# Start-up path of the encoder kernel: broadcast of g_mix through the TensorEngine, with the opening loads reordered

A Trainium2 kernel in Tile, reviewed for correctness before it was run.

## The reference

~~~python
import math
import jax, jax.numpy as jnp
from jax import lax
import numpy as np
D_MODEL = 1024
BATCH = 1
SEQ = 1024
DEPTH = 1
CHUNK = 64
Q_BLOCK = 128
POOL_WINDOWS = (2, 4, 8, 16)
N_POOL_GROUPS = len(POOL_WINDOWS)
POOL_GROUP_DIM = D_MODEL // 8
POOL_DIM = N_POOL_GROUPS * POOL_GROUP_DIM
N_HEADS = 8
HEAD_DIM = D_MODEL // 16
V_HEAD_DIM = 2 * HEAD_DIM
QK_DIM = N_HEADS * 2 * HEAD_DIM
V_DIM = N_HEADS * V_HEAD_DIM
IN_DIM = POOL_DIM + 2 * QK_DIM + V_DIM
D_FF = 4 * D_MODEL
N_BRANCHES = 2
EPS = 1e-6
kernel_name = "hybrid_pool_diffattn_gated_encoder"
def rmsnorm(x, g):
    xf = x.astype(jnp.float32)
    y = xf * lax.rsqrt(jnp.mean(xf * xf, axis=-1, keepdims=True) + EPS)
    return (y * g.astype(jnp.float32)).astype(x.dtype)
def head_rmsnorm(x, g):
    xf = x.astype(jnp.float32)
    return xf * lax.rsqrt(jnp.mean(xf * xf, axis=-1, keepdims=True) + EPS) * g.astype(jnp.float32)
def alibi_slopes(n):
    return jnp.asarray(np.array([2.0 ** (-8.0 * (i + 1) / n) for i in range(n)], dtype=np.float32))
def pool_mixer(u, w_grp, scale):
    B, S, _ = u.shape
    uf = u.astype(jnp.float32).reshape(B, S, N_POOL_GROUPS, POOL_GROUP_DIM)
    csum = jnp.pad(jnp.cumsum(uf, axis=1), ((0, 0), (1, 0), (0, 0), (0, 0)))
    t = jnp.arange(S)
    pooled = []
    for g, w in enumerate(POOL_WINDOWS):
        lo = jnp.maximum(t + 1 - w, 0)
        win_sum = csum[:, 1:, g] - csum[:, lo, g]
        cnt = (t + 1 - lo).astype(jnp.float32)
        pooled.append(win_sum / cnt[None, :, None])
    mixed = jnp.stack(pooled, axis=2) - uf
    y = jnp.einsum('bsgc,gcd->bsgd', mixed, w_grp.astype(jnp.float32))
    return (y.reshape(B, S, POOL_DIM) * scale.astype(jnp.float32)).astype(u.dtype)
def diff_attention(q, k, v, g_q, g_k, lam, g_sub, lambda_init):
    B, S = q.shape[0], q.shape[1]
    qn = head_rmsnorm(q, g_q) * (HEAD_DIM ** -0.5)
    kn = head_rmsnorm(k, g_k)
    vf = v.astype(jnp.float32)
    lam = lam.astype(jnp.float32)
    slopes = alibi_slopes(N_HEADS)
    pos = jnp.arange(S)
    key_chunk = pos // CHUNK
    nb = S // Q_BLOCK
    q_blocks = qn.reshape(B, nb, Q_BLOCK, N_HEADS, 2, HEAD_DIM).transpose(1, 0, 2, 3, 4, 5)
    q_pos = pos.reshape(nb, Q_BLOCK)
    neg = jnp.finfo(jnp.float32).min
    def block(args):
        qblk, qp = args
        s = jnp.einsum('bqhid,bkhid->bihqk', qblk, kn)
        dist = jnp.abs(qp[:, None] - pos[None, :]).astype(jnp.float32)
        bias = -slopes[:, None, None] * dist
        allowed = key_chunk[None, :] <= (qp // CHUNK)[:, None]
        s = jnp.where(allowed, s + bias, neg)
        p = jax.nn.softmax(s, axis=-1)
        a = p[:, 0] - lam * p[:, 1]
        return jnp.einsum('bhqk,bkhe->bqhe', a, vf)
    o = lax.map(block, (q_blocks, q_pos))
    o = o.transpose(1, 0, 2, 3, 4).reshape(B, S, N_HEADS, V_HEAD_DIM)
    o = head_rmsnorm(o, g_sub) * (1.0 - lambda_init)
    return o.reshape(B, S, V_DIM).astype(v.dtype)
def setup_inputs(seed: int = 0) -> dict:
    key = jax.random.key(seed)
    ks = jax.random.split(key, 20)
    f32 = jnp.float32
    def nrm(k, shape, fan_in):
        return jax.random.normal(k, shape, f32) * (fan_in ** -0.5)
    def gain(k, shape):
        return 1.0 + 0.05 * jax.random.normal(k, shape, f32)
    return {
        "x": jax.random.normal(ks[0], (BATCH, SEQ, D_MODEL), f32),
        "g_mix": gain(ks[1], (DEPTH, D_MODEL)),
        "w_in": nrm(ks[2], (DEPTH, D_MODEL, IN_DIM), D_MODEL),
        "w_pool_grp": nrm(ks[3], (DEPTH, N_POOL_GROUPS, POOL_GROUP_DIM, POOL_GROUP_DIM), POOL_GROUP_DIM),
        "pool_scale": gain(ks[4], (DEPTH, POOL_DIM)),
        "g_q": gain(ks[5], (DEPTH, HEAD_DIM)),
        "g_k": gain(ks[6], (DEPTH, HEAD_DIM)),
        "lambda_qk": 0.1 * jax.random.normal(ks[7], (DEPTH, 4, HEAD_DIM), f32),
        "g_sub": gain(ks[8], (DEPTH, V_HEAD_DIM)),
        "w_branch_pool": nrm(ks[9], (DEPTH, POOL_DIM, D_MODEL), POOL_DIM),
        "w_branch_attn": nrm(ks[10], (DEPTH, V_DIM, D_MODEL), V_DIM),
        "w_gate": nrm(ks[11], (DEPTH, D_MODEL, N_BRANCHES * D_MODEL), D_MODEL),
        "b_gate": 0.01 * jax.random.normal(ks[12], (DEPTH, N_BRANCHES * D_MODEL), f32),
        "w_out": nrm(ks[13], (DEPTH, D_MODEL, D_MODEL), D_MODEL),
        "g_ffn": gain(ks[14], (DEPTH, D_MODEL)),
        "w_up": nrm(ks[15], (DEPTH, D_MODEL, D_FF), D_MODEL),
        "w_down": nrm(ks[16], (DEPTH, D_FF, D_MODEL), D_FF),
    }
def reference(x, g_mix, w_in, w_pool_grp, pool_scale, g_q, g_k, lambda_qk, g_sub,
              w_branch_pool, w_branch_attn, w_gate, b_gate, w_out, g_ffn, w_up, w_down):
    B, S, _ = x.shape
    for l in range(DEPTH):
        lambda_init = 0.8 - 0.6 * math.exp(-0.3 * l)
        h = rmsnorm(x, g_mix[l])
        z = h @ w_in[l]
        u_pool = z[..., :POOL_DIM]
        q = z[..., POOL_DIM:POOL_DIM + QK_DIM].reshape(B, S, N_HEADS, 2, HEAD_DIM)
        k = z[..., POOL_DIM + QK_DIM:POOL_DIM + 2 * QK_DIM].reshape(B, S, N_HEADS, 2, HEAD_DIM)
        v = z[..., POOL_DIM + 2 * QK_DIM:].reshape(B, S, N_HEADS, V_HEAD_DIM)
        y_pool = pool_mixer(u_pool, w_pool_grp[l], pool_scale[l])
        lq = lambda_qk[l].astype(jnp.float32)
        lam = jnp.exp(jnp.sum(lq[0] * lq[1])) - jnp.exp(jnp.sum(lq[2] * lq[3])) + lambda_init
        y_attn = diff_attention(q, k, v, g_q[l], g_k[l], lam, g_sub[l], lambda_init)
        gates = jax.nn.sigmoid(h @ w_gate[l] + b_gate[l])
        merged = (gates[..., :D_MODEL] * (y_pool @ w_branch_pool[l])
                  + gates[..., D_MODEL:] * (y_attn @ w_branch_attn[l]))
        x = x + merged @ w_out[l]
        h2 = rmsnorm(x, g_ffn[l])
        x = x + jnp.square(jax.nn.relu(h2 @ w_up[l])) @ w_down[l]
    return x
_drawn_inputs = setup_inputs
def setup_inputs(seed=0):
    import zlib
    import numpy as np
    out = dict(_drawn_inputs(seed))
    spreads = {}
    factors = {'pool_scale': 2.671, 'g_q': 2.828, 'g_k': 2.782, 'g_sub': 2.739, 'b_gate': 8.0}
    for name, (base, spread) in spreads.items():
        noise = np.random.default_rng([zlib.crc32(name.encode()), seed]).standard_normal(out[name].shape)
        drawn = base * np.exp(spread * noise) if base else spread * noise
        out[name] = __import__('jax').numpy.asarray(drawn.astype(out[name].dtype))
    for name, factor in factors.items():
        out[name] = (out[name] * factor).astype(out[name].dtype)
    return out
~~~

## The kernel before

This version passed the check below.

Parts that the change does not touch are left out, as marked.

~~~python
from contextlib import ExitStack, contextmanager
import concourse.bass as bass
import concourse.tile as tile
from concourse import mybir
from concourse.masks import make_identity
from concourse._compat import with_exitstack
F32 = mybir.dt.float32
F32R = mybir.dt.float32r
I32 = mybir.dt.int32
AF = mybir.ActivationFunctionType
ALU = mybir.AluOpType
AX = mybir.AxisListType
PSUM = bass.MemoryType.PSUM
DRAM = bass.MemoryType.DRAM
P = 128
S = 1024
D = 1024
NT = S // P
NK = D // P
H = 8
HD = 64
POOLD = 512
WINDOWS = (2, 4, 8, 16)
EPS = 1e-6
MASKED = 1.0e30
BIG = 3.0e38
LAMBDA_INIT = 0.2
N_U, N_W, N_RAW, N_V = 11, 8, 2, 6
N_FW, N_FR, N_FO = 4, 2, 2
N_Q, N_QN = 3, 2
N_Z, N_S, N_T, N_F = 2, 2, 2, 1
N_YU = 5
N_QKVW = 8 * H
N_AHEAD_B, N_AHEAD_A = 5, 3
PREP_AT = (2, 4, 6, 8)
START = "x0 g w2u n0 w0 w1 x1 w3u p s0p s1 x2 s2p s3 x3"
NX = [-2, -1, 0, 0, 0, 1, 2, 3]
LX = [-2, -2, -2, -2, 0, 0, 1, 1]
FU = 170
N_SC = 8
FIRST_ACT = (
    "sq0 w0h w1h w2h T00h w3h w4h T02h T01h w5h w6h T03h w7h "
    "sq1 sq2 zq00 T10h T12h sq3 T11h sq4 V00h T20h lx T13h T22h T21h T23h zq01 V01h T30h T32h"
)
FIRST_DVE = (
    "hn00 hn01 w2l T00l w3l T02l T01l w6l T03l w7l rs1 hn10 hn11 rs2 zr00 gg lp zm00 T10l hn20 hn21 "
    "ls T12l rs3 T11l rs4 V00l qn00 T20l nl T13l T22l hn30 hn31 hn40 hn41 T21l T23l zr01 V01l T30l T32l"
)
FIRST_PE = "z00 tr10"
G_DIST, G_COLS = 1, 2
O = "B1 C2 H6 D3 R7 E4 F5 W-2 A0"
ORDER = [(w[0], int(w[1:])) for w in O.split()]
G_FIRST, G_Z = 9, 10
LATE = 700
N_OP, N_E1, N_E2, N_R1, N_R2 = 8, 11, 6, 4, 3
@with_exitstack
def encoder_kernel(
    ctx: ExitStack,
    tc: tile.TileContext,
    x: bass.AP,
    g_mix: bass.AP,
    w_in: bass.AP,
    w_pool_grp: bass.AP,
    pool_scale: bass.AP,
    g_q: bass.AP,
    g_k: bass.AP,
    lambda_qk: bass.AP,
    g_sub: bass.AP,
    w_branch_pool: bass.AP,
# ... lines 70 to 77 left out
):
# ... lines 79 to 83 left out
    const = ctx.enter_context(tc.tile_pool(name="const", bufs=1))
    units = ctx.enter_context(tc.tile_pool(name="units", bufs=1))
    dram = ctx.enter_context(tc.tile_pool(name="dram", bufs=1, space=DRAM))
    mix = ctx.enter_context(ExitStack())
    hp0 = [mix.enter_context(tc.tile_pool(name=f"hp0{i}", bufs=4)) for i in "ab"]
    hp1 = [mix.enter_context(tc.tile_pool(name=f"hp1{i}", bufs=4)) for i in "ab"]
    wpool = mix.enter_context(tc.tile_pool(name="wpool", bufs=1))
    rpool = mix.enter_context(tc.tile_pool(name="rpool", bufs=N_RAW))
    fp = mix.enter_context(tc.tile_pool(name="fp", bufs=1))
    attn = mix.enter_context(ExitStack())
    fq = attn.enter_context(tc.tile_pool(name="fq", bufs=1))
    up = attn.enter_context(tc.tile_pool(name="up", bufs=N_U))
    ps_z = mix.enter_context(tc.tile_pool(name="ps_z", bufs=N_Z, space=PSUM))
    ps_f = mix.enter_context(tc.tile_pool(name="ps_f", bufs=N_F, space=PSUM))
    hcount = [0, 0]
    def htile(shape, dt, name, th):
        hcount[th] += 1
        return (hp1 if th else hp0)[(hcount[th] - 1) // 4 % 2].tile(shape, dt, tag="H", name=name)
    def ut(shape, dt, name):
        return up.tile(shape, dt, tag="U", name=name)
    def raw(shape, name):
        return rpool.tile(shape, F32, tag="raw", name=name)
    def f(ap):
        return ap.bitcast(F32)
    marks = {}
    def split(hi, lo, src, lo_eng=None, key=None):
        a = nc.scalar.copy(hi, src)
        b = (lo_eng or nc.vector).tensor_tensor(lo, src, f(hi), op=ALU.subtract)
        if key:
            marks[key + "h"], marks[key + "l"] = a.ins, b.ins
        return b
    def queue_behind(ins, first):
        tc.add_manual_dep(
            ins, first.name,
            mybir.DependencyInfo(mybir.DependencyClass.NoSync, mybir.DependencyReason.DATA),
            reason="issue order",
        )
    def in_turn(keys):
        keys = keys.split()
        for a, b in zip(keys, keys[1:]):
            queue_behind(marks[b], marks[a])
    def mm3(ps, lhs_hi, lhs_lo, rhs_hi, rhs_lo, first, last, more=False):
        kw = {"skip_group_check": True} if more else {}
        nc.tensor.matmul(ps, lhs_hi, rhs_hi, start=first, stop=False, **kw)
        nc.tensor.matmul(ps, lhs_hi, rhs_lo, start=False, stop=False, **kw)
        return nc.tensor.matmul(ps, lhs_lo, rhs_hi, start=False, stop=last, **kw).ins
    def wt(shape, name):
        return wpool.tile(shape, F32R, tag="W", name=name, bufs=N_W)
    def fw_tile(shape, name):
        return wpool.tile(shape, F32R, tag="fw", name=name, bufs=N_FW)
    def fo_tile(name):
        return fp.tile([P, 576], F32, tag="fo", name=name, bufs=N_FO)
    def fr_tile(shape, name):
        return fp.tile(shape, F32, tag="fr", name=name, bufs=N_FR)
    def fu_tile(name):
        return fq.tile([P, S], F32, tag="fu", name=name)
    def load_cols2(src, c0, name, tile_fn):
# ... lines 141 to 143 left out
        for j in range(2):
            w = tile_fn([P, 2, 4, P], f"w{name}_{j}")
            split(w[:, 0], w[:, 1], rw[:, :, j * P : (j + 1) * P], nc.gpsimd)
            ws.append([w])
        return ws
    def load_rows(src, r0, c0, name, tile_fn):
# ... lines 150 to 152 left out
        for j in range(2):
            w = tile_fn([P, 2, 512], f"w{name}_{j}")
            split(w[:, 0], w[:, 1], rw[:, j, :])
            ws.append(w)
        return ws
    def proj_T(ps, ws, rhs, th, nk=NK):
# ... lines 159 to 163 left out
    def split_halves(rw, name, tile_fn):
        ts = []
        for th in range(2):
            t = tile_fn([P, 2, 512], F32R, f"{name}_{th}", th)
            split(t[:, 0, :], t[:, 1, :], rw[:, th * 512 : (th + 1) * 512])
            ts.append(t)
        return ts
    def load_split(src, r0, name, tile_fn):
        rw = raw([P, S], f"r{name}")
        loaded[name] = nc.sync.dma_start(rw, src[r0 : r0 + P, :]).ins
        return split_halves(rw, name, tile_fn)
    def y_scaled(d, rbs):
        rw = wpool.tile([P, S], F32, tag="W", name=f"ry{d}", bufs=N_W)
        nc.sync.dma_start(rw, y_dram[d * P : (d + 1) * P, :])
        n = S // len(rbs)
        for i, rb in enumerate(rbs):
            js = slice(i * n, (i + 1) * n)
            nc.sync.dma_start(rb, r_dram[d][js].partition_broadcast(P))
            nc.vector.scalar_tensor_tensor(rw[:, js], rw[:, js], gs, rb, op0=ALU.mult, op1=ALU.mult)
        return rw
    def pair(t):
        return t[:, 0, :], t[:, 1, :]
    def branch_pool(d, ws, ps_fn):
        gs_ = [gate_half(d, th) for th in range(2)]
        for th in range(2):
            ps = proj_T(ps_fn(f"bp{d}_{th}"), ws, lambda k, th: pair(ypT[k][th]), th, nk=4)
            nc.vector.tensor_tensor(mp[d, th], ps, gs_[th], op=ALU.mult)
    identf = units.tile([P, P], F32, name="identf")
    make_identity(nc, identf)
    mhalf = const.tile([P, NT], F32, name="mhalf")
    nc.gpsimd.memset(mhalf, -0.5)
    ones = units.tile([P, P], F32R, name="ones")
    nc.gpsimd.memset(f(ones), 1.0)
    inv = const.tile([P, 16], F32, name="inv")
    for i in range(16):
        nc.gpsimd.memset(inv[:, i : i + 1], 1.0 / (i + 1))
    cols = const.tile([P, 24], F32, name="cols")
    gs = const.tile([P, 1], F32, name="gs")
    zero = const.tile([P, 1], F32, name="zero")
    y_dram = dram.tile([D, S], F32, name="y_dram")
    r_dram = dram.tile([H, S], F32, name="r_dram")
    p_dram = dram.tile([POOLD, S], F32, name="p_dram")
    g_dram = dram.tile([2 * D, S], F32, name="g_dram")
    yd = dram.tile([S, D], F32, name="yd")
    def rsq(dst, ss, n, c):
        first = nc.vector.tensor_scalar(dst, ss, c, EPS, op0=ALU.mult, op1=ALU.add).ins
        nc.gpsimd.tensor_tensor(dst, dst, mhalf[:, :n], op=ALU.pow)
        return first
    def norm_transpose(xt, gb, t, dst, hn, small, banks, halves=False):
        th, c0 = t // 4, (t % 4) * P
        ss = small.tile([P, 1], F32, tag="ss", name=f"ss{t}", bufs=2)
        rs = small.tile([P, 1], F32, tag="rs", name=f"rs{t}", bufs=2)
        if halves:
            s1 = small.tile([P, 1], F32, tag="ss1", name=f"ss1{t}")
            marks[f"sq{t}"] = nc.scalar.activation(hn[:, 0:512], xt[:, 0:512], AF.Square, accum_out=ss).ins
            nc.vector.tensor_tensor_reduce(
                out=hn[:, 512:D], in0=xt[:, 512:D], in1=xt[:, 512:D],
                scale=1.0, scalar=D * EPS, op0=ALU.mult, op1=ALU.add, accum_out=s1,
            )
            nc.vector.tensor_scalar(rs, s1, ss, 1.0 / D, op0=ALU.add, op1=ALU.mult)
            nc.gpsimd.tensor_tensor(rs, rs, mhalf[:, 0:1], op=ALU.pow)
        else:
            marks[f"sq{t}"] = nc.scalar.activation(hn, xt, AF.Square, accum_out=ss).ins
            marks[f"rs{t}"] = rsq(rs, ss, 1, 1.0 / D)
        for j in range(2):
            js = slice(j * 512, (j + 1) * 512)
            marks[f"hn{t}{j}"] = nc.vector.scalar_tensor_tensor(
                hn[:, js], xt[:, js], rs, gb[:, js], op0=ALU.mult, op1=ALU.mult
            ).ins
            trp, trtag = banks[j % len(banks)]
            ps = trp.tile([P, 512], F32, tag=trtag, name=f"hps{t}_{j}")
            for i in range(4):
                k = 4 * j + i
                marks[f"tr{t}{k}"] = nc.tensor.transpose(
                    ps[:, i * P : (i + 1) * P], hn[:, k * P : (k + 1) * P], identf
                ).ins
            for i in range(2):
                kp = 2 * j + i
                src = ps[:, i * 256 : (i + 1) * 256].rearrange("p (a b) -> p a b", a=2)
                split(
                    dst[kp, th, 0][:, :, c0 : c0 + P], dst[kp, th, 1][:, :, c0 : c0 + P], src, key=f"T{t}{kp}"
                )
    def alloc_T(tile_fn, prefix, th):
        return {
            (kp, th, hl): tile_fn([P, 2, 512], F32R, f"{prefix}{kp}_{th}_{hl}", th)
            for kp in range(NK // 2)
            for hl in range(2)
        }
    with ExitStack() as ph:
        sq_pool = ph.enter_context(tc.tile_pool(name="sq", bufs=1))
        sp = ph.enter_context(tc.tile_pool(name="sp", bufs=1))
        ps_s = ph.enter_context(tc.tile_pool(name="ps_s", bufs=N_S, space=PSUM))
        ps_o = ph.enter_context(tc.tile_pool(name="ps_o", bufs=1, space=PSUM))
        ps_t = ph.enter_context(tc.tile_pool(name="ps_t", bufs=N_T, space=PSUM))
        def s1(shape, dt, name, tag, bufs=1):
            return sq_pool.tile(shape, dt, tag=tag, name=name, bufs=bufs)
        xs = {}
        def utf(shape, name):
            return ut(shape, F32, name)
        def kv_tiles(h):
            K = [ut([P, 2, 512], F32R, f"K{h}_{i}") for i in range(2)]
            V = [ut([P, 4, 2, P], F32R, f"V{h}_{i}") for i in range(2)]
            KV[h] = (K, V)
        def load_x(t):
            xs[t] = ut([P, D], F32, f"x{t}")
            for c in range(0, D, 512 if t == 0 else D):
                e = c + 512 if t == 0 else D
                nc.sync.dma_start(xs[t][:, c:e], x[t * P : (t + 1) * P, c:e])
        w_qkv = w_in[:, POOLD:].rearrange("(kk p) (s c) -> p kk s c", p=P, s=3)
        Wh = {}
        raws = {}
        def load_w(h, kp, raw_fn=raw):
            rw = raw_fn([P, 2, 384], f"rqkv{h}_{kp}")
            for i in range(2):
                marks[f"lw{h}{2 * kp + i}"] = (nc.scalar if h == 0 and kp == 2 else nc.sync).dma_start(
                    rw[:, i, :].rearrange("p (s c) -> p s c", s=3),
                    w_qkv[:, 2 * kp + i, :, h * P : (h + 1) * P],
                ).ins
            raws[h, kp] = rw
        def norm_x(t):
            if t % 4 == 0:
                hT.update(alloc_T(htile, "hT", t // 4))
            if FU >> t & 1:
                hn = fu_tile(f"hn{t}")
            else:
                hn = ut([P, D], F32, f"hn{t}")
            banks = [(ps_t, "tr"), (ps_s, "sc")][: 2 if t < N_SC else 1]
            norm_transpose(xs.pop(t), gmb, t, hT, hn, sp, banks, t == 0)
        def split_w(h, kp, eng):
            rw = raws.pop((h, kp))
            for i in range(2):
                w = wt([P, 2, 384], f"wqkv{h}_{2 * kp + i}")
                split(w[:, 0, :], w[:, 1, :], rw[:, i, :], eng, "" if h else f"w{2 * kp + i}")
                Wh.setdefault(h, []).append(w)
        KV = {}
        hT = {}
        for w in START.split():
            if w[0] == "x":
                load_x(int(w[1]))
            elif w[0] == "n":
                norm_x(int(w[1]))
            elif w[0] == "w":
                load_w(0, int(w[1]), utf if w[2:] else raw)
            elif w[0] == "s":
                split_w(0, int(w[1]), nc.gpsimd if w[2:] else nc.vector)
            elif w[0] == "p":
                gqk = sp.tile([P, 2, HD], F32, name="gqk")
                nc.sync.dma_start(gqk[:, 0, :], g_q[0].partition_broadcast(P))
                nc.sync.dma_start(gqk[:, 1, :], g_k[0].partition_broadcast(P))
                lqk = s1([P, 4, HD], F32, "lqk", "oq")
                nc.sync.dma_start(lqk, lambda_qk[0].partition_broadcast(P))
            elif w[0] == "g":
                gmb = ut([P, D], F32, "gmb")
                nc.scalar.dma_start(gmb, g_mix[0].partition_broadcast(P))
        rows = sp.tile([32, P], F32, name="rows")
        nc.gpsimd.memset(rows, 0.0)
        nc.sync.dma_start(rows[0:16, :], b_gate[0].rearrange("(r p) -> r p", p=P))
        nc.sync.dma_start(rows[16:20, :], pool_scale[0].rearrange("(r p) -> r p", p=P))
        nc.sync.dma_start(rows[20:21, :], g_sub)
        dist = s1([P, S], F32, "dist", "dist")
        def distances():
            di = ut([P, S], I32, "di")
            nc.gpsimd.iota(di, pattern=[[-1, S]], base=S - P, channel_multiplier=1)
            nc.scalar.activation(dist, di, AF.Abs)
            nc.gpsimd.memset(dist[0:64, S - 64 : S], MASKED)
        def columns():
            cols_ps = ps_t.tile([P, 512], F32, tag="tr", name="cols_ps")
            nc.tensor.transpose(cols_ps[:, 0:32], rows, identf[0:32, 0:32])
            nc.vector.tensor_copy(cols, cols_ps[:, 0:24])
            nc.vector.tensor_scalar(gs, cols[:, 20:21], 1.0 - LAMBDA_INIT, None, op0=ALU.mult)
        def small_params():
            marks["gg"] = nc.vector.scalar_tensor_tensor(
                gg, gqk[:, 0, :], HD ** -0.5, gqk[:, 1, :], op0=ALU.mult, op1=ALU.mult
            ).ins
            marks["lp"] = nc.vector.tensor_tensor(lp, lqk[:, 0:4:2, :], lqk[:, 1:4:2, :], op=ALU.mult).ins
            marks["ls"] = nc.vector.tensor_reduce(ls, lp, axis=AX.X, op=ALU.add).ins
            marks["lx"] = nc.scalar.activation(ls, ls, AF.Exp).ins
            marks["nl"] = nc.vector.scalar_tensor_tensor(
                nlam, ls[:, 1:2], -LAMBDA_INIT, ls[:, 0:1], op0=ALU.add, op1=ALU.subtract
            ).ins
        gg = sp.tile([P, HD], F32, name="gg")
        lp = sp.tile([P, 2, HD], F32, name="lp")
        ls = sp.tile([P, 2], F32, name="ls")
        nlam = sp.tile([P, 1], F32, name="nlam")
# ... lines 348 to 350 left out
        SS = {}
        gghs = {}
        def head_start(h):
            gghs[h] = sp.tile([P, HD], F32, tag="ggh", name=f"ggh{h}", bufs=2)
            nc.gpsimd.tensor_scalar(gghs[h], gg, -(2.0 ** (h + 1)), None, op0=ALU.mult)
            kv_tiles(h)
            Zs[h] = sp.tile([P, 2, NT], F32, tag="Z", name=f"Z{h}", bufs=2)
            SS[h] = sp.tile([P, NT], F32, tag="SS", name=f"SS{h}", bufs=2)
        def stage_qkv(h, t):
            th, c0 = t // 4, (t % 4) * P
            z = ps_z.tile([P, 512], F32, tag="z", name=f"z{h}_{t}")
            st[h, t] = {"z": z}
            for k in range(NK):
                l_hi = hT[k // 2, th, 0][:, k % 2, c0 : c0 + P]
                l_lo = hT[k // 2, th, 1][:, k % 2, c0 : c0 + P]
                w = Wh[h][k]
                marks[f"z{h}{t}"] = mm3(z[:, 0:384], l_hi, l_lo, w[:, 0, :], w[:, 1, :], k == 0, k == NK - 1)
                yield
        def stage_prep(h, t):
            th = t // 4
            V, ggh = KV[h][1], gghs[h]
            z = st[h, t]["z"]
            sq = s1([P, 256], F32, f"sq{h}_{t}", "sq")
            ms = sp.tile([P, 4], F32, tag="ms", name=f"ms{h}_{t}", bufs=3)
            key = f"{h}{t}"
            marks["zq" + key] = nc.scalar.activation(sq, z[:, 0:256], AF.Square).ins
            marks["zr" + key] = nc.vector.tensor_reduce(
                ms, sq.rearrange("p (a b) -> p a b", a=4), axis=AX.X, op=ALU.add
            ).ins
            marks["zm" + key] = rsq(ms, ms, 4, 1.0 / HD)
            split(V[th][:, t % 4, 0, :], V[th][:, t % 4, 1, :], z[:, 256:384], key="V" + key)
            qn = s1([P, 2, 2, HD], F32, f"qn{h}_{t}", "qn", N_QN)
            marks["qn" + key] = nc.vector.tensor_tensor(
                qn.rearrange("p m a b -> p a m b"),
                z[:, 0:256].rearrange("p (a m b) -> p a m b", a=2, m=2),
                ms.rearrange("p (a m) -> p a m", a=2).unsqueeze(3).broadcast_to([P, 2, 2, HD]),
                op=ALU.mult,
            ).ins
            nc.gpsimd.tensor_tensor(
                qn[:, :, 1, :], qn[:, :, 1, :], ggh.unsqueeze(1).broadcast_to([P, 2, HD]), op=ALU.mult
            )
            st[h, t] = {"qn": qn}
            yield
        def stage_qkT(h, t):
            th, c0 = t // 4, (t % 4) * P
            K, qn = KV[h][0][th], st[h, t]["qn"]
            tr = ps_t.tile([P, 512], F32, tag="tr", name=f"tk{h}_{t}")
            for m in range(2):
                nc.tensor.transpose(
                    tr[:, m * P : (m + 1) * P], qn[:, m, :, :].rearrange("p a b -> p (a b)"), identf
                )
            Q = s1([P, 2, 2, P], F32R, f"Q{h}_{t}", "Q", N_Q)
            q, k = (tr[a * HD : (a + 1) * HD, 0 : 2 * P].rearrange("p (m c) -> p m c", m=2) for a in range(2))
            at_q, at_k = slice(0, HD), slice(HD, P)
            k_hi, q_hi = K[at_k, :, c0 : c0 + P], Q[at_q, :, 1, :]
            nc.scalar.copy(k_hi, k)
            nc.vector.tensor_tensor(K[at_q, :, c0 : c0 + P], k, f(k_hi), op=ALU.subtract)
            nc.scalar.copy(q_hi, q)
            nc.vector.tensor_tensor(Q[at_k, :, 1, :], q, f(q_hi), op=ALU.subtract)
            nc.vector.tensor_tensor(Q[at_q, :, 0, :], q, f(q_hi), op=ALU.subtract)
            nc.scalar.copy(Q[at_k, :, 0, :], q)
            st[h, t]["Q"] = Q
            yield
        def stage_scores(h, t):
            K, Q = KV[h][0], st[h, t]["Q"]
# ... lines 416 to 421 left out
            nm = sp.tile([P, 2, 2], F32, tag="nm", name=f"nm{h}_{t}", bufs=3)
            Z = Zs[h]
            o0 = S - P - P * t
            for i in range(2):
                last = None
                for c in range(0, n, 512):
                    w = min(512, n - c)
                    sc = ps_s.tile([P, 512], F32, tag="sc", name=f"sc{h}_{t}_{i}_{c}")
                    rhs = K[c // 512][:, i, 0:w]
                    dst = sc[:, 0:w]
                    if w == P:
                        rhs = rhs.unsqueeze(1).broadcast_to([P, 2, P])
                        dst = sc[:, 0 : 2 * P].rearrange("p (a b) -> p a b", a=2)
                    nc.tensor.matmul(dst, Q[:, i, 0, :], rhs, start=True, stop=False)
                    nc.tensor.matmul(dst, Q[:, i, 1, :], rhs, start=False, stop=True)
                    acc = nm[:, i, c // 512 : c // 512 + 1]
                    nc.vector.tensor_tensor_reduce(
# ... lines 439 to 450 left out
            cf = sp.tile([P, 1], F32, tag="cf", name=f"cf{h}_{t}", bufs=3)
            nc.vector.reciprocal(cf, Z[:, 1, t : t + 1])
            nc.vector.scalar_tensor_tensor(cf, cf, Z[:, 0, t : t + 1], nlam, op0=ALU.mult, op1=ALU.mult)
            nc.vector.scalar_tensor_tensor(
                s[0][:, 0:n], s[1][:, 0:n], cf, s[0][:, 0:n], op0=ALU.mult, op1=ALU.add
            )
            if (h, t) == (H - 1, NT - 1):
                nc.vector.tensor_scalar(zero, Z[:, 1, t : t + 1], 0.0, None, op0=ALU.mult)
            st[h, t]["a"] = s[0]
            yield
        def new_AT(h, p):
            ATs[h, p] = [ut([P, 2, 2, 256], F32R, f"AT{h}_{p}_{j}") for j in range(p + 1)]
        def stage_aT(h, t):
# ... lines 464 to 468 left out
            for j in range((t + 4) // 4):
                nb = min(4, t + 1 - 4 * j)
                ta = ps_t.tile([P, 512], F32, tag="tr", name=f"ta{h}_{t}_{j}")
                for i in range(nb):
                    nc.tensor.transpose(
                        ta[:, i * P : (i + 1) * P], a[:, (4 * j + i) * P : (4 * j + i + 1) * P], identf
                    )
# ... lines 476 to 483 left out
        def stage_pv(h, p):
            V, rooms = KV[h][1], ATs.pop((h, p))
            po = ps_o.tile([P, 512], F32, tag="o", name=f"po{h}_{p}")
            both = po.rearrange("p (d c) -> p d c", d=2)
            nkt = 2 * p + 2
            order = [*range(nkt - 2), nkt - 1, nkt - 2] if p else [0, 1]
            for i, kt in enumerate(order):
                v_hi, v_lo = (V[kt // 4][:, kt % 4, d, :] for d in range(2))
                a = rooms[kt // 2][:, :, kt % 2, :]
                if kt < nkt - 1:
                    nc.tensor.matmul(both, v_hi, a, start=i == 0, stop=False)
                    nc.tensor.matmul(po[:, 0:256], v_lo, a[:, 0, :], start=False, stop=i == nkt - 1)
                else:
                    for v in (v_hi, v_lo):
                        nc.tensor.matmul(both[:, :, P:256], v, a[:, :, P:256], start=False, stop=i == nkt - 1 and v is v_lo)
                if i % 2 and i < nkt - 1:
                    yield
            oS = s1([P, 256], F32, f"oS{h}_{p}", "oS", 2)
            oq = s1([P, 256], F32, f"oq{h}_{p}", "oq")
            nc.scalar.copy(oS, po[:, 256:512])
            nc.vector.tensor_tensor(oS, po[:, 0:256], oS, op=ALU.add)
            nc.scalar.activation(oq, oS, AF.Square)
            nc.scalar.dma_start(y_dram[h * P : (h + 1) * P, p * 256 : (p + 1) * 256], oS)
            oqs = s1([P, 2, 256], F32R, f"oqs{h}_{p}", "oqs")
            split(oqs[:, 0, :], oqs[:, 1, :], oq)
            st[h, p, "o"] = (po, oq, oqs)
            yield
        def stage_ssq(h, p):
            po, oq, oqs = st.pop((h, p, "o"))
            nc.tensor.matmul(po[:, 256:512], ones, oqs[:, 0, :], start=True, stop=False)
            nc.tensor.matmul(po[:, 256:512], ones, oqs[:, 1, :], start=False, stop=True)
            for i in range(2):
                nc.vector.tensor_tensor_reduce(
                    out=oq[:, i * P : (i + 1) * P], in0=po[:, 256 + i * P : 256 + (i + 1) * P], in1=identf,
                    scale=1.0, scalar=0.0, op0=ALU.mult, op1=ALU.add,
                    accum_out=SS[h][:, 2 * p + i : 2 * p + i + 1],
                )
            yield
        def stage_norm(h):
            rz = sp.tile([P, NT], F32, tag="rz", name=f"rz{h}")
            r = sp.tile([P, NT], F32, tag="r", name=f"r{h}")
            nc.vector.reciprocal(rz, Zs[h][:, 0, :])
            nc.vector.tensor_tensor(r, SS[h], rz, op=ALU.mult)
            nc.vector.tensor_tensor(r, r, rz, op=ALU.mult)
            nc.vector.tensor_scalar(r, r, 1.0 / P, EPS, op0=ALU.mult, op1=ALU.add)
            nc.gpsimd.tensor_tensor(r, r, mhalf, op=ALU.pow)
            nc.gpsimd.tensor_tensor(r, r, rz, op=ALU.mult)
            tr = ps_t.tile([P, 512], F32, tag="tr", name=f"trr{h}")
            nc.tensor.transpose(tr[0:NT, 0:P], r, identf)
            rT = sp.tile([NT, P], F32, tag="rT", name=f"rT{h}")
            nc.scalar.copy(rT, tr[0:NT, 0:P])
            nc.scalar.dma_start(r_dram[h].rearrange("(t q) -> t q", q=P), rT)
            yield
        small_params()
        N = H * NT
        def stage(w, g):
# ... lines 540 to 550 left out
            elif w == "E":
                yield from stage_aT(h, t)
            elif w == "F" and t % 2:
                yield from stage_pv(h, t // 2)
            elif w == "H" and t % 2:
                yield from stage_ssq(h, t // 2)
            elif w == "R" and t == NT - 1:
                yield from stage_norm(h)
            elif w == "W" and t == 0 and h:
                for kp in range(NK // 2):
                    load_w(h, kp)
                    split_w(h, kp, nc.gpsimd)
        for g in range(-2, N + 8):
            for t in range(4, NT):
# ... lines 565 to 574 left out
            for tok in ORDER:
# ... lines 576 to 578 left out
                here = tc.cur_priority
                if tok[0] in "HR" and i == N - 1:
                    tc.cur_priority += LATE
                next(gens[tok], None)
# ... lines 583 to 589 left out
    def fill_w(src, c0, name):
        ws = []
        for j in range(2):
# ... lines 593 to 596 left out
            w = fw_tile([P, 2, 4, P], f"fw{name}_{j}")
            stored["lo"] = split(w[:, 0], w[:, 1], rw, nc.gpsimd).ins
            ws.append(w)
        return ws
    nb = [0]
    def spare_bank(name):
        nb[0] += 1
        pool, tag = (ps_f, "f") if nb[0] % 3 == 0 else (ps_z, "z")
        return pool.tile([P, 512], F32, tag=tag, name=name)
    def fill_bank(name):
        return ps_f.tile([P, 512], F32, tag="f", name=name)
    def fill_proj(ws, th, name, bank_fn=fill_bank):
        ps = bank_fn(name)
        for k in range(NK):
            w = ws[k // 4]
            mm3(
                ps, w[:, 0, k % 4, :], w[:, 1, k % 4, :],
                hT[k // 2, th, 0][:, k % 2, :], hT[k // 2, th, 1][:, k % 2, :], k == 0, k == NK - 1,
            )
        return ps
    def pool_group(g):
        win = WINDOWS[g]
        ws = fill_w(w_in, g * P, f"pool{g}")
        rg = fr_tile([P, P], f"rgrp{g}")
        nc.sync.dma_start(rg, w_pool_grp[g])
        wg = fq.tile([P, 2, P], F32R, tag="wg", name=f"wgrp{g}")
        split(wg[:, 0, :], wg[:, 1, :], rg, nc.gpsimd)
        u = fu_tile(f"u{g}")
        for th in range(2):
            ps = fill_proj(ws, th, f"u{g}_{th}")
# ... lines 627 to 646 left out
            m = fq.tile([P, 2, 512], F32R, tag="mx", name=f"mix{g}_{th}")
            split(m[:, 0, :], m[:, 1, :], cur[:, n0:n])
            yield
            ps = ps_f.tile([P, 512], F32, tag="f", name=f"yp{g}_{th}")
# ... lines 651 to 670 left out
    wa_dram = dram.tile([28, P, 2, 512], F32, name="wa_dram")
    ORDER_BA = [(j, kk) for j in "1267543" for kk in range(4)]
    def weight_unit(src, digits, kk, ch):
        cs = slice(ch * 256, (ch + 1) * 256)
        q = fq.tile([P, 4, 256], F32, tag="mx", name=f"wq{kk}_{ch}")
# ... lines 676 to 722 left out
    vpool = attn.enter_context(tc.tile_pool(name="vpool", bufs=1))
    pb = mix.enter_context(tc.tile_pool(name="pb", bufs=5, space=PSUM))
    nbank = [0, 0]
    def bank(name):
        nbank[0] += 1
        i = nbank[0] % 8
        if 1 <= i <= 3:
            return (ps_f if i == 3 else ps_z).tile([P, 512], F32, tag="f" if i == 3 else "z", name=name)
        return pb.tile([P, 512], F32, tag="b", name=name)
# ... lines 732 to 743 left out
    def row_factors(d):
        return [fq.tile([P, S], F32, tag=("fu", "mx")[d % 2], name=f"rb{d}")]
# ... lines 746 to 764 left out
    def h_slab(name):
        return hp0[1].tile([P, 2, 512], F32, tag="H", name=name)
# ... lines 767 to 797 left out
    def split_b(n):
# ... lines 799 to 801 left out
        yb_ba[n] = yb = vpool.tile([P, 2, 512], F32R, tag="B", name=f"yb{n}", bufs=6)
        split(yb[:, 0, :], yb[:, 1, :], b)
        if j == "2":
            first_sums(kk)
            second_sums(kk)
    def ba_step(banks, n):
        j, kk = ORDER_BA[n]
        wa, yb = wa_ba.pop(n), yb_ba.pop(n)
# ... lines 810 to 819 left out
    def merged(d, th, c):
        mT[d, th] = t = (hp1[1 - d // 4] if th else hp0[d // 4]).tile([P, 2, 512], F32R, tag="H", name=f"mT{d}_{th}")
        split(t[:, 0, :], t[:, 1, :], c)
    for i, (a_, th) in enumerate(((0, 0), (2, 0), (4, 1), (6, 1), (4, 0), (6, 0), (0, 1), (2, 1))):
        t = hp1[i // 4].tile([P, 2, 512], F32, tag="H", name=f"mp{a_}_{th}")
# ... lines 825 to 844 left out
    kept_ba = {}
    def copies(name, banks, tiles):
        kept_ba[name] = slabs(tiles)
        for c, ps in zip(kept_ba[name], banks):
            nc.scalar.copy(c, ps)
    def plus(name, banks):
        for c, ps in zip(kept_ba[name], banks):
            nc.vector.tensor_tensor(c, ps, c, op=ALU.add)
# ... lines 853 to 885 left out
    def pool_of(stack, name, bufs, space=None, side=None):
        kw = {} if space is None else {"space": space}
        return stack.enter_context(
            tc.tile_pool(name=name, bufs=bufs, reuse_waits="tile", side=side, **kw)
# ... lines 890 to 897 left out
    edge = ctx.enter_context(tc.tile_pool(name="edge", bufs=1, side="right"))
    nc.gpsimd.memset(edge.tile([P, 120], F32, name="edge"), 0.0)
# ... lines 900 to 904 left out
    Bq = {
        q: tuple(nb_pool.tile([P, 4, 512], F32R, tag="h", name=f"B{q}{i}") for i in "hl")
        for q in ("11", "21")
    }
    gfb = nt.tile([P, D], F32, name="gfb")
# ... lines 910 to 912 left out
    def out_proj(ws, t, dh):
        th, c0 = t // 4, (t % 4) * P
        cs = slice(dh * 512, (dh + 1) * 512)
        if t not in y:
            y[t] = py.tile([P, D], F32, tag="y", name=f"y{t}")
        nc.sync.dma_start(y[t][:, cs], x[t * P : (t + 1) * P, cs])
        if th:
            ps = pb.tile([P, 512], F32, tag="b", name=f"op{t}_{dh}")
# ... lines 921 to 930 left out
    def w_room(shape, name):
        return wpool.tile(shape, F32R, tag="W", name=name, bufs=N_W)
    def h_room(shape, name):
        return hp0[1].tile(shape, F32R, tag="H", name=name)
# ... lines 935 to 943 left out
    def norm_token(t, bank_fn):
        ss = const.tile([P, 2], F32, tag="nss", name=f"nss{t}", bufs=2)
        rs = const.tile([P, 1], F32, tag="nrs", name=f"nrs{t}", bufs=2)
# ... lines 947 to 969 left out
    nd = dram.tile([2, 4, P, 4, P], F32, name="nd")
# ... lines 971 to 1005 left out
    def ev(name, shape=(P, 512)):
        return e1.tile(list(shape), F32, tag="ev", name=name)
    for q in ("T2", "T1", "T3", "22", "T4"):
        Bq[q] = tuple(hpT[q].tile([P, 4, 512], F32R, tag="h", name=f"B{q}{i}") for i in "hl")
    kept_b = {}
    T1s = {}
    def second_half(t, between=None):
# ... lines 1013 to 1016 left out
        b12, b22 = norm_token(t, lambda j, name: bm.tile([P, 512], F32, tag="ZWY"[j], name=name))
# ... lines 1018 to 1048 left out
    NP = w_up.shape[1] // 256
    U_NAMES = ("11", "12", "22", "S1", "S2", "S3", "S4")
    ud = {
        (n, q): dram.tile([P, 2, 512], F32, name=f"ud{n}_{q}") for n in U_NAMES for q in range(NP // 2)
    }
    SIDES = {
# ... lines 1055 to 1057 left out
    ADDS = "673"
# ... lines 1059 to 1065 left out
    def a_op(p, name, src, eng):
        a = (pw1 if name == "11" else pw).tile([P, 2, 4, P], F32R, tag="op", name=f"A{name}_{p}")
        last[f"A{name}_{p}"] = split(a[:, 0], a[:, 1], src, eng).ins
        return a
    def up_pair(p):
        cols_p = w_up[:, p * 2 * P : (p + 1) * 2 * P].rearrange("(kk p) (i c) -> i p kk c", p=P, i=2)
        def load(i, pool_):
            r = pool_.tile([P, NK, P], F32, tag="rw", name=f"wu{p}_{i}")
            nc.sync.dma_start(r, cols_p[i])
            return {f"{i + 1}{j + 1}": r[:, 4 * j : 4 * j + 4, :] for j in range(2)}
        A = load(0, pr1)
        X = bx.tile([P, 512], F32, tag="X", name=f"X{p}", bufs=4)
        Y = (bm if p % 2 else bx).tile([P, 512], F32, tag="Y", name=f"Y{p}")
# ... lines 1079 to 1082 left out
        C = {}
# ... lines 1084 to 1096 left out
        S1, S2, S3, S4 = (
            (e2 if p % 3 or i > 2 else es).tile([P, 4, P], F32, tag="sm", name=f"s{i}_{p}")
# ... lines 1099 to 1106 left out
        Z = zp.tile([P, 512], F32, tag=zt, name=f"Z{p}", bufs=zb)
# ... lines 1108 to 1117 left out
        W = bm.tile([P, 512], F32, tag="W", name=f"W{p}")
# ... lines 1119 to 1142 left out
    AHEAD = 4
# ... lines 1144 to 1197 left out
    NQ = NP // 2
    T1s, T2s = {}, {}
    def kept(tag, q):
        return pd.tile([P, 2, 512], F32, tag=tag, name=f"{tag}_{q}", bufs=NQ)
    def keep(name):
        return pd.tile([P, 512], F32, tag="kp", name=name, bufs=12)
    def quarter(j, q, ab, dh):
        nraw[1] += j not in "1t"
        first = q % 4 < 2 if j == "1" else j != "t" and nraw[1] % 3 == 0
        r = prws[0 if first else 1].tile([P, 2, 512], F32, tag="rw", name=f"wd{j}_{q}_{ab}{dh}")
# ... lines 1208 to 1236 left out
    def operands(j, q):
        nraw[0] += 1
        ur = purs[nraw[0] > 2 and nraw[0] % 2].tile([P, 2, 512], F32, tag="ur", name=f"ur{j}_{q}")
        nc.sync.dma_start(ur, ud[SIDES[j][0], q])
        out_ = []
        for n, src, pool_ in (("u", ur, puo), ("w", second(j, q), pwo)):
            hi, lo = (pool_.tile([P, 2, 512], F32R, tag="op", name=f"{n}{j}_{q}{x}") for x in "hl")
# ... lines 1244 to 1246 left out
    ends = NQ - 1, NQ - 3
    def d_step(banks, j, q, ops, ts):
        uh, ul, wh, wl = ops
        for i in range(2):
# ... lines 1251 to 1261 left out
    def last_step(ps, j, q, ops, half):
        uh, ul, wh, wl = ops
        c, cs = slice(3 * P, 4 * P), slice(half * 256, half * 256 + 256)
        for i in range(2):
# ... lines 1266 to 1268 left out
            )
    def d_product(banks, j, final=None, early={}):
        for q in range(NQ - 2 if final else NQ):
            d_step(banks, j, q, early.get(q) or operands_behind(j, q), range(4))
# ... lines 1273 to 1285 left out
    def residual(name, t, dh):
        r = pd.tile([P, 512], F32, tag="yr", name=f"{name}{t}{dh}", bufs=3)
        nc.sync.dma_start(r, yd[t * P : (t + 1) * P, dh * 512 : (dh + 1) * 512])
        return r
    def with_residual(banks, name, th, dh):
        got = []
        for t in range(4):
# ... lines 1293 to 1295 left out
        return got
    def finish_out(banks, parts, th, dh, rest=None):
        for t in range(4):
            add(dve, parts[t], banks[t], parts[t])
# ... lines 1300 to 1307 left out
    def four(tag):
        return [bd.tile([P, 512], F32, tag=tag, name=f"D{tag}{t}", bufs=4) for t in range(4)]
# ... lines 1310 to 1317 left out
    DX = four("a")
    d_product(DX, "1", early=early)
    x1 = with_residual(DX, "x1y", 0, 0)
    DY = four("b")
# ... lines 1322 to 1325 left out
    DZ = four("b")
# ... lines 1327 to 1333 left out
    DV = four("a")
    rest = bd.tile([P, 512], F32, tag="b", name="Drest", bufs=4)
    d_product(DV, "4", rest)
    finish_out(DV, U3, 1, 0, rest)
_INS = [
# ... lines 1339 to 1341 left out
_OUTS = [((1, 1024, 1024), "float32")]
def kernel(**inputs):
# ... lines 1344 to 1350 left out
    for name in _INS:
        a = _np.ascontiguousarray(inputs[name])
        arrays[f"in_{name}_dram"] = a
        args.append(nc.dram_tensor(f"in_{name}_dram", a.shape, _mybir.dt.from_np(a.dtype), kind="ExternalInput").ap())
    for i, (shape, dtype) in enumerate(_OUTS):
        dt = _mybir.dt.from_np(_np.dtype(dtype))
        args.append(nc.dram_tensor(f"out_{i}_dram", shape, dt, kind="ExternalOutput").ap())
# ... lines 1358 to 1363 left out
~~~

## The change

The start of the kernel waits on loads, so the 128-partition broadcast DMA of `g_mix` is replaced by a one-row load. Two K=1 fp32 matmuls against a row of ones spread that row into two PSUM banks that are idle at the start. The first token tile reads the gain directly from PSUM, and ScalarE copies it into `gmb` for the later tiles. All the first head's weight loads now go on the sync queue, and the small q/k/lambda parameters are issued behind the last early x load.

~~~diff
--- before.py
+++ after.py
@@ -32,13 +32,14 @@
 N_YU = 5
 N_QKVW = 8 * H
 N_AHEAD_B, N_AHEAD_A = 5, 3
 PREP_AT = (2, 4, 6, 8)
-START = "x0 g w2u n0 w0 w1 x1 w3u p s0p s1 x2 s2p s3 x3"
+START = "x0 g n0 w0 w1 w2u w3u x1 s0p s1 x2 s2p s3 x3 p"
 NX = [-2, -1, 0, 0, 0, 1, 2, 3]
 LX = [-2, -2, -2, -2, 0, 0, 1, 1]
 FU = 170
 N_SC = 8
+N_GP = 1
 FIRST_ACT = (
     "sq0 w0h w1h w2h T00h w3h w4h T02h T01h w5h w6h T03h w7h "
     "sq1 sq2 zq00 T10h T12h sq3 T11h sq4 V00h T20h lx T13h T22h T21h T23h zq01 V01h T30h T32h"
 )
@@ -227,9 +228,9 @@
             marks[f"rs{t}"] = rsq(rs, ss, 1, 1.0 / D)
         for j in range(2):
             js = slice(j * 512, (j + 1) * 512)
             marks[f"hn{t}{j}"] = nc.vector.scalar_tensor_tensor(
-                hn[:, js], xt[:, js], rs, gb[:, js], op0=ALU.mult, op1=ALU.mult
+                hn[:, js], xt[:, js], rs, gb[j], op0=ALU.mult, op1=ALU.mult
             ).ins
             trp, trtag = banks[j % len(banks)]
             ps = trp.tile([P, 512], F32, tag=trtag, name=f"hps{t}_{j}")
             for i in range(4):
@@ -256,9 +257,9 @@
         ps_o = ph.enter_context(tc.tile_pool(name="ps_o", bufs=1, space=PSUM))
         ps_t = ph.enter_context(tc.tile_pool(name="ps_t", bufs=N_T, space=PSUM))
         def s1(shape, dt, name, tag, bufs=1):
             return sq_pool.tile(shape, dt, tag=tag, name=name, bufs=bufs)
-        xs = {}
+        xs, x_loads = {}, []
         def utf(shape, name):
             return ut(shape, F32, name)
         def kv_tiles(h):
             K = [ut([P, 2, 512], F32R, f"K{h}_{i}") for i in range(2)]
@@ -267,16 +268,16 @@
         def load_x(t):
             xs[t] = ut([P, D], F32, f"x{t}")
             for c in range(0, D, 512 if t == 0 else D):
                 e = c + 512 if t == 0 else D
-                nc.sync.dma_start(xs[t][:, c:e], x[t * P : (t + 1) * P, c:e])
+                x_loads.append(nc.sync.dma_start(xs[t][:, c:e], x[t * P : (t + 1) * P, c:e]).ins)
         w_qkv = w_in[:, POOLD:].rearrange("(kk p) (s c) -> p kk s c", p=P, s=3)
         Wh = {}
         raws = {}
         def load_w(h, kp, raw_fn=raw):
             rw = raw_fn([P, 2, 384], f"rqkv{h}_{kp}")
             for i in range(2):
-                marks[f"lw{h}{2 * kp + i}"] = (nc.scalar if h == 0 and kp == 2 else nc.sync).dma_start(
+                marks[f"lw{h}{2 * kp + i}"] = nc.sync.dma_start(
                     rw[:, i, :].rearrange("p (s c) -> p s c", s=3),
                     w_qkv[:, 2 * kp + i, :, h * P : (h + 1) * P],
                 ).ins
             raws[h, kp] = rw
@@ -287,9 +288,10 @@
                 hn = fu_tile(f"hn{t}")
             else:
                 hn = ut([P, D], F32, f"hn{t}")
             banks = [(ps_t, "tr"), (ps_s, "sc")][: 2 if t < N_SC else 1]
-            norm_transpose(xs.pop(t), gmb, t, hT, hn, sp, banks, t == 0)
+            gb = g_ps if t < N_GP else [gmb[:, 0:512], gmb[:, 512:D]]
+            norm_transpose(xs.pop(t), gb, t, hT, hn, sp, banks, t == 0)
         def split_w(h, kp, eng):
             rw = raws.pop((h, kp))
             for i in range(2):
                 w = wt([P, 2, 384], f"wqkv{h}_{2 * kp + i}")
@@ -307,15 +309,24 @@
             elif w[0] == "s":
                 split_w(0, int(w[1]), nc.gpsimd if w[2:] else nc.vector)
             elif w[0] == "p":
                 gqk = sp.tile([P, 2, HD], F32, name="gqk")
-                nc.sync.dma_start(gqk[:, 0, :], g_q[0].partition_broadcast(P))
-                nc.sync.dma_start(gqk[:, 1, :], g_k[0].partition_broadcast(P))
+                with tc.issue_after(x_loads[-1]):
+                    nc.sync.dma_start(gqk[:, 0, :], g_q[0].partition_broadcast(P))
+                with tc.issue_after(x_loads[-1]):
+                    nc.sync.dma_start(gqk[:, 1, :], g_k[0].partition_broadcast(P))
                 lqk = s1([P, 4, HD], F32, "lqk", "oq")
-                nc.sync.dma_start(lqk, lambda_qk[0].partition_broadcast(P))
+                with tc.issue_after(x_loads[-1]):
+                    nc.sync.dma_start(lqk, lambda_qk[0].partition_broadcast(P))
             elif w[0] == "g":
                 gmb = ut([P, D], F32, "gmb")
-                nc.scalar.dma_start(gmb, g_mix[0].partition_broadcast(P))
+                g_row = fu_tile("g_row")
+                nc.scalar.dma_start(g_row[0:1, :], g_mix)
+                banks = (ps_o, "o"), (ps_f, "f")
+                g_ps = [pool.tile([P, 512], F32, tag=tag, name=f"g_ps{tag}") for pool, tag in banks]
+                for j, ps in enumerate(g_ps):
+                    nc.tensor.matmul(ps, f(ones)[0:1, :], g_row[0:1, j * 512 : (j + 1) * 512], start=True, stop=True)
+                    marks[f"gc{j}"] = nc.scalar.copy(gmb[:, j * 512 : (j + 1) * 512], ps).ins
         rows = sp.tile([32, P], F32, name="rows")
         nc.gpsimd.memset(rows, 0.0)
         nc.sync.dma_start(rows[0:16, :], b_gate[0].rearrange("(r p) -> r p", p=P))
         nc.sync.dma_start(rows[16:20, :], pool_scale[0].rearrange("(r p) -> r p", p=P))
~~~

## The check

The check is the build for the chip, then a run in the instruction-level simulator with its race detector on. The run must end, and the outputs must be finite and agree with the reference within bounds. The ways it can end:

A. it passes
B. a data race: two accesses to the same memory (SBUF, PSUM or DRAM) that nothing orders, a PSUM bank conflict among them
C. a semaphore race: a wait that different increments can meet, or an increment or clear that is not ordered with a wait and can change what the wait sees
D. deadlock or hang: instructions wait on each other for ever, whether the build finds the cycle, the simulator stops, or the run times out
E. NaN or inf turns up in an output or on the way
F. wrong values: finite, but they differ from the reference by more than the check allows
G. a read of memory that was never written or still holds another tile's data, or an access out of bounds
H. the build refuses the kernel: no space, an operand or instruction that the hardware rules do not allow, or a check of the builder such as low-precision accumulation
I. the chip stops the program with an error

## The review, before the run

**PSUM banks of the broadcast.** The pools take `ps_z` 2, `ps_f` 1, `ps_s` 2, `ps_o` 1 and `ps_t` 2, which is 8 banks, and no pool is added. `g_pso` and `g_psf` are the first tiles of tags "o" and "f". The next users are `po0_0` and the fill banks, both traced later. They wait for the release of the gain tiles, which depends on the matmul, the copy and `hn00`/`hn01`. Each output is [128, 512] fp32, exactly one bank, with `start=True, stop=True`.

**ScalarE and VectorE on one bank.** `marks[f"gc{j}"] = nc.scalar.copy(gmb..., ps)` and `hn0{j}` both read the same bank, and no data edge joins them. The PSUM page of the Trainium skill counts two simultaneous reads as a collision, so this needs ordering. Tile's bank tracker serializes same-bank pairs within a tensor. The old, passing code already relies on it: in `stage_qkT`, `nc.scalar.copy(Q[at_k, :, 0, :], q)` and the two VectorE subtractions of `q` read the same quadrants with no other edge. The order here is gc0, hn00 and gc1, hn01, and nothing makes it circular.

**Issue-order chains.** `FIRST_ACT` begins with `sq0`, and gc0/gc1 are in no chain. Tag U's first writes go x0, gmb, hn0, so gc0 precedes sq0. It needs only the `g_row` DMA, `ones` and a matmul, none of which waits on sq0. `FIRST_PE` constrains only `z00 tr10`. `FIRST_DVE` starts at hn00, which needs gc0 and rs. No cycle found.

**U slots (11).** The old first-write order was x0, gmb, w2, hn0, x1, w3, x2, x3. The new one is x0, gmb, hn0, w2, w3, x1, x2, x3. It is the same eight tiles, all of which fit without a release. Everything after them is unchanged.

**"fu" slot (bufs=1).** FU=170 gives hn1, hn3, hn5 and hn7 this slot. `g_row` now comes first and ends with the two matmuls, so sq1's write of hn1 waits on PE. Only row 0 is written and only row 0 is read.

**Parameters behind x3.** `p` now stands after `x3`, so `x_loads[-1]` is the x3 load, traced earlier and on the same engine. `gg` and `lp` sit in the VectorE chain after zr00 and now wait for x3. That load holds the eighth U slot and waits on nothing in the chain. `lqk` is still the first "oq" tile.

**Weight loads.** kp=2 moves from the scalar to the sync queue. Raw tiles still run w0, w1 (two buffers), and the W tiles keep the order s0p, s1, s2p, s3. The `lw` marks may be used in parts not shown. A uniform sync engine should make such ordering simpler.

**Shapes and legality.** `g_mix` is (1, 1024) into `g_row[0:1, :]`, the same pattern as the `g_sub` load. Both matmul operands are F32 on partition 0, K=1, M=128, N=512. The `scalar_tensor_tensor` has one PSUM tensor input, with x and the pointer scalar in SBUF, so the one-PSUM-input limit holds. `gb[j]` is a tile from `g_ps` or a 512-column slice of `gmb`. The visible caller passes a list in both cases. `g_ps` is bound before `n0` runs.

**Numerics.** Each output is 1.0 × g with a single term. The operands are F32, not F32R, so the gain is not cut to the reduced format that the hi/lo splits work around. Tile 0 and the other tiles see the same gain values.

**Least trusted place.** The shared reads of `g_ps` by ScalarE and VectorE come first, followed by the slot and issue-order interaction around gc0, sq0 and the reordered loads. Existing code of the same kind closes the first. The slot count closes the second.

Chances: A 0.88, B 0.03, C 0.01, D 0.03, E 0.005, F 0.015, G 0.01, H 0.02, I 0.00.

Forecast: A.

## The result

The version passed the check.

## An earlier try

An earlier version of this change deadlocked:

~~~text
DeadlockException: Deadlock detected!
Tile rqkv1_0_824 (needed by I-825, InstDMACopy from kernel.py::279) is waiting for a slot of tag 'raw' of pool 'rpool' (bufs=2); all of that tag's slots are held by rqkv0_0_193, rqkv0_1_196.
Tile wq0_1_6857 (needed by I-6858, InstDMACopy from kernel.py::686) is waiting for a slot of tag 'mx' of pool 'fq' (bufs=1); all of that tag's slots are held by wq0_0_6762.
Tile frgate3_0_6981 (needed by I-6982, InstDMACopy from kernel.py::602) is waiting for a slot of tag 'fr' of pool 'fp' (bufs=2); all of that tag's slots are held by frgate2_0_6886, frgate2_1_6891.
Tile fwgate2_0_6888 (needed by I-6889, InstTensorCopy from kernel.py::111) is waiting for a slot of tag 'fw' of pool 'wpool' (bufs=4); all of that tag's slots are held by fwgate0_0_6698, fwgate0_1_6703, fwgate1_0_6793, fwgate1_1_6798.
If the tiles on a line above must be live at the same time, raise bufs= for their tag or give some of them another tag.
  line 1366, in kernel: with _tile.TileContext(nc, schedule_with_timeline_sim=True) as tc:
~~~

From that version to this one:

~~~diff
--- before.py
+++ after.py
@@ -32,22 +32,22 @@
 N_YU = 5
 N_QKVW = 8 * H
 N_AHEAD_B, N_AHEAD_A = 5, 3
 PREP_AT = (2, 4, 6, 8)
 START = "x0 g n0 w0 w1 w2u w3u x1 s0p s1 x2 s2p s3 x3 p"
 NX = [-2, -1, 0, 0, 0, 1, 2, 3]
 LX = [-2, -2, -2, -2, 0, 0, 1, 1]
 FU = 170
 N_SC = 8
-N_GP = 2
+N_GP = 1
 FIRST_ACT = (
     "sq0 w0h w1h w2h T00h w3h w4h T02h T01h w5h w6h T03h w7h "
-    "sq1 gc0 sq2 gc1 zq00 T10h T12h sq3 T11h sq4 V00h T20h lx T13h T22h T21h T23h zq01 V01h T30h T32h"
+    "sq1 sq2 zq00 T10h T12h sq3 T11h sq4 V00h T20h lx T13h T22h T21h T23h zq01 V01h T30h T32h"
 )
 FIRST_DVE = (
     "hn00 hn01 w2l T00l w3l T02l T01l w6l T03l w7l rs1 hn10 hn11 rs2 zr00 gg lp zm00 T10l hn20 hn21 "
     "ls T12l rs3 T11l rs4 V00l qn00 T20l nl T13l T22l hn30 hn31 hn40 hn41 T21l T23l zr01 V01l T30l T32l"
 )
 FIRST_PE = "z00 tr10"
 G_DIST, G_COLS = 1, 2
 O = "B1 C2 H6 D3 R7 E4 F5 W-2 A0"
 ORDER = [(w[0], int(w[1:])) for w in O.split()]
@@ -252,30 +252,30 @@
         }
     with ExitStack() as ph:
         sq_pool = ph.enter_context(tc.tile_pool(name="sq", bufs=1))
         sp = ph.enter_context(tc.tile_pool(name="sp", bufs=1))
         ps_s = ph.enter_context(tc.tile_pool(name="ps_s", bufs=N_S, space=PSUM))
         ps_o = ph.enter_context(tc.tile_pool(name="ps_o", bufs=1, space=PSUM))
         ps_t = ph.enter_context(tc.tile_pool(name="ps_t", bufs=N_T, space=PSUM))
         def s1(shape, dt, name, tag, bufs=1):
             return sq_pool.tile(shape, dt, tag=tag, name=name, bufs=bufs)
-        xs = {}
+        xs, x_loads = {}, []
         def utf(shape, name):
             return ut(shape, F32, name)
         def kv_tiles(h):
             K = [ut([P, 2, 512], F32R, f"K{h}_{i}") for i in range(2)]
             V = [ut([P, 4, 2, P], F32R, f"V{h}_{i}") for i in range(2)]
             KV[h] = (K, V)
         def load_x(t):
             xs[t] = ut([P, D], F32, f"x{t}")
             for c in range(0, D, 512 if t == 0 else D):
                 e = c + 512 if t == 0 else D
-                nc.sync.dma_start(xs[t][:, c:e], x[t * P : (t + 1) * P, c:e])
+                x_loads.append(nc.sync.dma_start(xs[t][:, c:e], x[t * P : (t + 1) * P, c:e]).ins)
         w_qkv = w_in[:, POOLD:].rearrange("(kk p) (s c) -> p kk s c", p=P, s=3)
         Wh = {}
         raws = {}
         def load_w(h, kp, raw_fn=raw):
             rw = raw_fn([P, 2, 384], f"rqkv{h}_{kp}")
             for i in range(2):
                 marks[f"lw{h}{2 * kp + i}"] = nc.sync.dma_start(
                     rw[:, i, :].rearrange("p (s c) -> p s c", s=3),
                     w_qkv[:, 2 * kp + i, :, h * P : (h + 1) * P],
@@ -304,22 +304,25 @@
                 load_x(int(w[1]))
             elif w[0] == "n":
                 norm_x(int(w[1]))
             elif w[0] == "w":
                 load_w(0, int(w[1]), utf if w[2:] else raw)
             elif w[0] == "s":
                 split_w(0, int(w[1]), nc.gpsimd if w[2:] else nc.vector)
             elif w[0] == "p":
                 gqk = sp.tile([P, 2, HD], F32, name="gqk")
-                nc.sync.dma_start(gqk[:, 0, :], g_q[0].partition_broadcast(P))
-                nc.sync.dma_start(gqk[:, 1, :], g_k[0].partition_broadcast(P))
+                with tc.issue_after(x_loads[-1]):
+                    nc.sync.dma_start(gqk[:, 0, :], g_q[0].partition_broadcast(P))
+                with tc.issue_after(x_loads[-1]):
+                    nc.sync.dma_start(gqk[:, 1, :], g_k[0].partition_broadcast(P))
                 lqk = s1([P, 4, HD], F32, "lqk", "oq")
-                nc.sync.dma_start(lqk, lambda_qk[0].partition_broadcast(P))
+                with tc.issue_after(x_loads[-1]):
+                    nc.sync.dma_start(lqk, lambda_qk[0].partition_broadcast(P))
             elif w[0] == "g":
                 gmb = ut([P, D], F32, "gmb")
                 g_row = fu_tile("g_row")
                 nc.scalar.dma_start(g_row[0:1, :], g_mix)
                 banks = (ps_o, "o"), (ps_f, "f")
                 g_ps = [pool.tile([P, 512], F32, tag=tag, name=f"g_ps{tag}") for pool, tag in banks]
                 for j, ps in enumerate(g_ps):
                     nc.tensor.matmul(ps, f(ones)[0:1, :], g_row[0:1, j * 512 : (j + 1) * 512], start=True, stop=True)
                     marks[f"gc{j}"] = nc.scalar.copy(gmb[:, j * 512 : (j + 1) * 512], ps).ins
~~~

## Which parts matter

Each of these was run through the same check:

- the change without its part at lines 271 to 271 (from `nc.sync.dma_start(xs[t][:, c:e], x[t * P : (t + 1) * P, c:e])`) of the kernel before: was refused by the build ("IndexError: list index out of range /   line 1370, in kernel: encoder_kernel(tc, *args) /   line 313, in encoder_kernel: with tc.issue_after(x_loads[-1]):")
- the change without its part at lines 278 to 278 (from `marks[f"lw{h}{2 * kp + i}"] = (nc.scalar if h == 0 and kp == 2 else nc`) of the kernel before: passed the check
- the change without its part at lines 291 to 317 (from `norm_transpose(xs.pop(t), gmb, t, hT, hn, sp, banks, t == 0)`) of the kernel before: was refused by the build ("AssertionError: scalar_tensor_tensor partition size mismatch: AP[0] has 128 partitions, AP[2] has 1024 partitions /   line 1360, in kernel: encoder_kernel(tc, *args) /   line 305, in encoder_kernel: norm_x(int(w[1]))")

## Why

**Issue order against slot order.** This is the riskiest place, and an earlier try deadlocked, most likely here. Tag "U" is first written in code order: x0, gmb, hn0, and later x1. The first write of `gmb` is gc0, in START's "g" step. The first write of `hn0` is sq0's, in "n0". So gc0 comes before sq0 in code, and sq0 may not take a slot for hn0 before gc0 has taken one for gmb.

In the version that passed, gc0 and gc1 are in no chain. For data they need the `g_row` load, `ones` and a matmul, and by tag order gmb follows x0, which a load on the sync queue writes. FIRST_ACT starts at sq0, so gc0 can run ahead of it.

In the earlier try FIRST_ACT contained `"sq1 gc0 sq2 gc1 zq00`. The chain then placed gc0 behind sq1, and sq1 behind sq0, while sq0 still had to follow gc0 through tag "U". That is a cycle, although only eight "U" tiles stand in START against 11 slots.

The tool's first line fits this. In code order the holders `rqkv0_0` and `rqkv0_1` come first (steps w0 and w1), and the waiter `rqkv1_0` comes later, in head 1's `load_w`. The waiter needs a "raw" slot. The holders give theirs up after their splits, whose ScalarE copies w0h to w3h stand behind sq0 in FIRST_ACT. The "mx", "fr" and "fw" lines concern later work, and much of the code that would free those tiles is left out.

The tool names no "U" tile, so the cycle through gmb is reasoned from the code and the slot rule. Three things changed between the two tries: gc0 and gc1 left the chain, `N_GP` went from 2 to 1, and the parameter loads gained `issue_after`. They were not run separately.

**Two engines on one PSUM bank.** `nc.scalar.copy(gmb[:, j * 512 : (j + 1) * 512], ps)` and the VectorE gain multiply `hn0{j}` both read one bank of `g_ps`. Bank tracking orders the pair as traced: gc0 before hn00, gc1 before hn01. The run with the race detector on reported nothing. An unordered pair could have been a bank conflict (not run).

**Banks "o" and "f".** Each pool has one buffer. The gain tiles are the first of their tags. `po0_0` and the fill banks come later in code and wait until the copy and the multiply have read the bank. No gain reader waits for those later tiles.

**The "fu" slot.** `g_row` comes before hn1 and is last read by the two matmuls. Only partition 0 is written, and `g_row[0:1, ...]` reads only that.

**Parameters behind x3.** "p" is the last step, so `x_loads[-1]` is the x3 load, on the same engine. Without the change to `load_x` the list is empty, and the build stopped with "IndexError: list index out of range".

**Gain indexing.** `gb[j]` needs a list. With the caller, the parameter loads and the "g" step put back, the build refused: "AP[0] has 128 partitions, AP[2] has 1024 partitions". That run and the IndexError run show which parts belong together and say nothing about timing or slots.

**Weight queue.** With the kp=2 loads put back on the scalar queue the kernel also passed, so that move is not needed for the result.

**Numerics.** Each broadcast value is one product 1.0 × g, on operands viewed as F32. The outputs agreed within bounds. An F32R operand there was not run.

## On a chip

The PSUM page of the Trainium skill says that ScalarE and VectorE reads of one bank and quadrant at the same time end with an error status and mostly wrong data, so on a chip the pair gc0/hn00 rests on the generated ordering. Nothing shown settles whether a chip run gives exactly the simulator's fp32 values for the K=1 matmul, or whether the new load order starts faster.

## The review in hindsight

The forecast was right, and the step that bears most on the earlier failure was right too: "gc0/gc1 are in no chain. Tag U's first writes go x0, gmb, hn0, so gc0 precedes sq0." The earlier try broke at exactly that point, by the most likely reading, when gc0 stood after sq1 in the chain.

One statement is weaker than it sounds. "The slot count closes the second" gives the wrong reason. START puts eight tiles in 11 slots whether or not gc0 is in the chain, so the count cannot tell the two versions apart. What closes the point is that gc0 is free to issue before sq0.

The review also says that the x3 load "waits on nothing in the chain". That speaks of the VectorE chain and holds there. There is a link to the ScalarE chain that it does not mention: in tag "U", x3 is first written after hn0, whose first write in code is sq0, the head of FIRST_ACT. The link is harmless, because sq0 does not need `gg` or `lp`.

The ranking put the shared PSUM reads first and the issue-order interaction second. The earlier failure puts the interaction first.

## What to carry to other kernels

When an instruction makes the first write to a tile of a shared tag, treat the tag's code order as a dependency and lay it over every hand-written issue chain. A chain entry that puts an earlier tile's first writer behind a later tile's can close a cycle while slots are still free. A deadlock message that lists only full tags may show the stalled work behind the cycle, so follow each holder back to the instruction that should release it. When a producer and its consumer change shape together, as `gb` did here, check every caller.
